# A change to a kernel

A Trainium2 kernel in raw Bass for eight cores. Each change is traced through the code before it is run; then its result is given, and at the end why.

## The inputs

From the reference program:

~~~python
D_MODEL = 2048
BATCH = 16
SEQ = 2048
DEPTH = 2
D_MIX = D_MODEL
GROUP_DIM = 128
N_GROUPS = D_MIX // GROUP_DIM
MLA_WIDTH = D_MIX // 2
V_HEAD_DIM = 128
MLA_HEADS = MLA_WIDTH // V_HEAD_DIM
QK_NOPE_DIM = 128
QK_ROPE_DIM = 64
Q_LORA_RANK = 512
KV_LORA_RANK = 512
ROPE_THETA = 10000.0
Q_BLOCK = 128
CONF_WIDTH = D_MIX // 4
CONF_KERNEL = 31
SC_WIDTH = D_MIX - MLA_WIDTH - CONF_WIDTH
SC_KERNEL = 3
D_FF = 256 * ((8 * D_MODEL // 3 + 255) // 256)
IN_WIDTH = Q_LORA_RANK + KV_LORA_RANK + QK_ROPE_DIM + 2 * CONF_WIDTH + 3 * SC_WIDTH
RMS_EPS = 1e-6
LN_EPS = 1e-5
kernel_name = "hymba_mla_conformer_shortconv_macaron"
def setup_inputs(seed: int = 0) -> dict:
    key = jax.random.key(seed)
    ks = jax.random.split(key, 24)
    f32 = jnp.float32
    L = DEPTH
    def w(k, shape, fan_in):
        return jax.random.normal(k, shape, f32) * (fan_in ** -0.5)
    def gain(k, shape):
        return 1.0 + 0.02 * jax.random.normal(k, shape, f32)
    def small(k, shape):
        return 0.02 * jax.random.normal(k, shape, f32)
    return {
        "x": jax.random.normal(ks[0], (BATCH, SEQ, D_MODEL), f32),
        "ffn1_norm": gain(ks[1], (L, D_MODEL)),
        "ffn1_w_gate": w(ks[2], (L, D_MODEL, D_FF), D_MODEL),
        "ffn1_w_up": w(ks[3], (L, D_MODEL, D_FF), D_MODEL),
        "ffn1_w_down": w(ks[4], (L, D_FF, D_MODEL), D_FF),
        "mix_norm": gain(ks[5], (L, D_MODEL)),
        "w_in": w(ks[6], (L, D_MODEL, IN_WIDTH), D_MODEL),
        "q_norm": gain(ks[7], (L, Q_LORA_RANK)),
        "w_uq": w(ks[8], (L, Q_LORA_RANK, MLA_HEADS * (QK_NOPE_DIM + QK_ROPE_DIM)), Q_LORA_RANK),
        "kv_norm": gain(ks[9], (L, KV_LORA_RANK)),
        "w_ukv": w(ks[10], (L, KV_LORA_RANK, MLA_HEADS * (QK_NOPE_DIM + V_HEAD_DIM)), KV_LORA_RANK),
        "conf_dw_w": w(ks[11], (L, CONF_KERNEL, CONF_WIDTH), CONF_KERNEL),
        "conf_dw_b": small(ks[12], (L, CONF_WIDTH)),
        "conf_ln_g": gain(ks[13], (L, CONF_WIDTH)),
        "conf_ln_b": small(ks[14], (L, CONF_WIDTH)),
        "sc_w": w(ks[15], (L, SC_KERNEL, SC_WIDTH), SC_KERNEL),
        "mix_out_norm": gain(ks[16], (L, N_GROUPS, GROUP_DIM)),
        "w_o": w(ks[17], (L, D_MIX, D_MODEL), D_MIX),
        "ffn2_norm": gain(ks[18], (L, D_MODEL)),
        "ffn2_w_gate": w(ks[19], (L, D_MODEL, D_FF), D_MODEL),
        "ffn2_w_up": w(ks[20], (L, D_MODEL, D_FF), D_MODEL),
        "ffn2_w_down": w(ks[21], (L, D_FF, D_MODEL), D_FF),
        "final_norm": gain(ks[22], (D_MODEL,)),
    }
~~~

## The kernel

This version passes the check below. Parts that the changes do not touch are left out, as marked.

~~~python
import numpy as np
from contextlib import ExitStack
import concourse.bass as bass
import concourse.mybir as mybir
from concourse.bass_utils import run_bass_kernel_spmd
F32 = mybir.dt.float32
BF16 = mybir.dt.bfloat16
ALU = mybir.AluOpType
AF = mybir.ActivationFunctionType
D = 2048
KC = 16
DFF = 5632
FC = 44
NPART = 4
FPP = 11
T = 512
H = 8
NS = 6
NH = 5
NHO = 2
RMS_EPS = 1e-6
LN_EPS = 1e-5
SCALE = float(192 ** -0.5)
NPL = 220
LAG = 6
MM = 0.216
KINDS = {
    'g1': (44, 2048), 'u1': (44, 2048), 'd1': (64, 1408),
# ... lines 29 to 35 stand in the diff
        self.nc = nc
        self.stack = stack
        self.h = dict(pe=nc.tensor, act=nc.scalar, dve=nc.vector, pool=nc.gpsimd, sp=nc.sync)
        self.cnt = {}
        self.sem = {}
        self.semkey = {}
        self.seen = {e: {} for e in self.h}
        self.res = {}
# ... lines 44 to 58 left out
    def _wait(self, eng, stamp):
        sem, key, val, peng = stamp
        if peng == eng:
            if eng == 'pe':
                return
        if val <= 0 or self.seen[eng].get(key, 0) >= val:
            return
        self.h[eng].wait_ge(sem, val)
        self.nwait += 1
        self.seen[eng][key] = val
    def _deps(self, eng, reads, writes):
        need = {}
        def add(stamp):
            k = stamp[1]
            if k not in need or need[k][2] < stamp[2]:
                need[k] = stamp
# ... lines 75 to 85 left out
        for s in need.values():
            self._wait(eng, s)
# ... lines 88 to 98 left out
    def op(self, eng, name, kw, reads=(), writes=()):
# ... lines 100 to 105 left out
    def mm(self, groups, reads=(), writes=()):
        self._deps('pe', reads, writes)
        ins = None
        for out, pairs, start, stop in groups:
            n = len(pairs)
            for i, (l, r) in enumerate(pairs):
                ins = self.nc.tensor.matmul(out, l, r, start=(start and i == 0), stop=(stop and i == n - 1))
                self.ninst += 1
        self.cnt['pe'] += 1
        ins.then_inc(self.sem['pe'], 1)
        self._commit(self._stamp('pe'), 'pe', reads, writes)
    def dma(self, q, out, in_, reads=(), writes=(), semname='d', serialize=True, commit=True):
        ds = self.dsem.get(semname)
        if ds is None:
            ds = [self._newsem(semname), 0]
            self.dsem[semname] = ds
        if serialize and ds[1] > 0:
            self._wait(q, (ds[0], semname, ds[1], 'dma'))
        self._deps(q, reads, writes)
        ins = self.h[q].dma_start(out=out, in_=in_)
        ds[1] += 16
        ins.then_inc(ds[0], 16)
        self.ninst += 1
        stamp = (ds[0], semname, ds[1], 'dma')
        if commit:
            self._commit(stamp, 'dma:' + semname, reads, writes)
        return stamp
    def wait_all_dma(self, eng):
        for name, ds in self.dsem.items():
            if ds[1] > 0:
                self._wait(eng, (ds[0], name, ds[1], 'dma'))
class Step:
    __slots__ = ('loads', 'fn', 'w', 'rel')
    def __init__(self, fn, loads=(), w=0.0, rel=None):
        self.loads = list(loads)
        self.fn = fn
        self.w = w
        self.rel = [x for x in self.loads if x[0] == 'w'] if rel is None else rel
# ... lines 144 to 166 left out
def build(nL, nS, S):
# ... lines 168 to 170 left out
    NV = nS * NT
    NPAR = nL * NPL + 16
    xT = nc.dram_tensor("xT", [NV * KC * 128, T], F32, kind="ExternalInput").ap()
# ... lines 174 to 186 left out
    par_d = nc.dram_tensor("par", [128, NPAR], F32, kind="ExternalInput").ap()
    cst_d = nc.dram_tensor("cst", [128, S], F32, kind="ExternalInput").ap()
    msk_d = nc.dram_tensor("msk", [128, 128], F32, kind="ExternalInput").ap()
    dmat_d = nc.dram_tensor("dmat", [128, 128], F32, kind="ExternalInput").ap()
    with ExitStack() as stack:
# ... lines 192 to 196 left out
        sgt = sb("sgt", [128, 2, T], F32)
        slots = sb("slots", [128, NS, 2048], BF16)
        par = sb("par_sb", [128, NPAR], F32)
        ones = sb("ones", [128, 128], BF16)
        mask = sb("mask", [128, 128], BF16)
        dmat = sb("dmat_sb", [128, 128], F32)
# ... lines 203 to 208 left out
        rsM = sb("rsM", [128, T], F32)
        rsS = sb("rsS", [128, T], F32)
        smb = sb("smb", [128, 4, T], BF16)
        accP = sb("accP", [128, T], F32)
# ... lines 213 to 220 left out
        accL = sb("accL", [128, T], F32)
# ... lines 222 to 230 left out
        ps = stack.enter_context(nc.psum_tensor("ps", [128, 8, 512], F32))
# ... lines 232 to 259 left out
        sch = Sched(nc, stack)
        rot = {}
        def nxt(name, n):
            v = rot.get(name, 0)
            rot[name] = v + 1
            return v % n
        def bankM():
            return nxt('M', 3)
        def bankA():
            return 4 + nxt('A', 4)
        def tmp():
            i = nxt('T', 3)
            return tmpt[:, i, :], ('tmp', i)
        def act(out, in_, func, reads, writes, **kw):
            sch.op('act', 'activation', dict(out=out, in_=in_, func=func, **kw), reads, writes)
        def tt(out, in0, in1, op, reads, writes, eng='dve'):
            sch.op(eng, 'tensor_tensor', dict(out=out, in0=in0, in1=in1, op=op), reads, writes)
        def stt(out, in0, scalar, in1, op0, op1, reads, writes):
            sch.op('dve', 'scalar_tensor_tensor',
                   dict(out=out, in0=in0, scalar=scalar, in1=in1, op0=op0, op1=op1), reads, writes)
        def ts(out, in0, s1, s2, op0, op1, reads, writes):
            kw = dict(out=out, in0=in0, scalar1=s1, scalar2=s2, op0=op0)
            if s2 is not None:
                kw['op1'] = op1
            sch.op('dve', 'tensor_scalar', kw, reads, writes)
        def pc(c):
# ... lines 286 to 291 stand in the diff
        def wload(kind, l, idx):
            nsl, W = KINDS[kind]
# ... lines 294 to 299 stand in the diff
                def wb():
# ... lines 301 to 318 stand in the diff
            sch.dma('pool', out=hin[:, i, :], in_=hd[buf][r0:r0 + 128, :],
                    reads=[('hd', buf, v, kc)], writes=[('hin', i)], semname="hin%d" % i)
            return i
        def hok(buf, v, kc):
            return buf == 'x' or (buf, v, kc) in produced
        def hstore(buf, v, kc, i):
            r0 = (v * KC + kc) * 128
            sch.dma('pool', out=hd[buf][r0:r0 + 128, :], in_=hout[:, i, :],
                    reads=[('hout', i)], writes=[('hd', buf, v, kc)], semname="hout%d" % i)
            produced.add((buf, v, kc))
        def sumsq(src, skey, acc, akey, first):
            sk = skey if isinstance(skey, list) else [skey]
            if first:
                act(acc[:, :], src, AF.Square, sk, [akey])
            else:
                i = nxt('sqt', 2)
                act(sqt[:, i, :], src, AF.Square, sk, [('sqt', i)])
                tt(acc[:, :], acc[:, :], sqt[:, i, :], ALU.add, [akey, ('sqt', i)], [akey])
        def fin1(acc, akey, i):
            act(smb[:, i, :], acc[:, :], AF.Copy, [akey], [('smb', i)])
        def rstd_from(ps_ap, pkey, out_ap, okey, scale, eps):
            act(lnt[:, :], ps_ap, AF.Ln, [pkey], ['lnt'], scale=scale, bias=eps)
            act(out_ap, lnt[:, :], AF.Exp, ['lnt'], [okey], scale=-0.5)
        def fin2(bank, rs, rkey, i):
            sch.mm([(ps[:, bank, :], [(ones[:, :], smb[:, i, :])], True, True)],
                   reads=[('smb', i), 'ones'], writes=[('ps', bank)])
            rstd_from(ps[:, bank, :], ('ps', bank), rs[:, :], rkey, 1.0 / D, RMS_EPS)
        def rs_store(buf, v, rs, rkey):
            sch.dma('pool', out=rsd[buf][v * 128:(v + 1) * 128, :], in_=rs[:, :],
                    reads=[rkey], writes=[('rsd', buf, v)], semname="rst_" + buf)
        def rs_load(buf, v, rs, rkey):
            assert ('rsd', buf, v) in sch.res, (buf, v)
            sch.dma('pool', out=rs[:, :], in_=rsd[buf][v * 128:(v + 1) * 128, :],
                    reads=[('rsd', buf, v)], writes=[rkey], semname="rld_" + str(rkey))
        xkM = [('xnM', kc) for kc in range(KC)]
        xkS = [('xnS', kc) for kc in range(KC)]
        class FFN:
            def __init__(self, which, l, s, t):
                self.which, self.l, self.s, self.t = which, l, s, t
                self.v = s * NT + t
                self.k = ('g1', 'u1', 'd1') if which == 1 else ('g2', 'u2', 'd2')
# ... lines 360 to 367 left out
            def prep(self):
                st = []
                v = self.v
                if self.src == 'x':
                    for kc in range(KC):
                        st.append(Step(lambda i, kc=kc: sumsq(hin[:, i, :], ('hin', i), accP, 'accP', kc == 0),
                                       [('h', 'x', v, kc)]))
                    st.append(Step(lambda: fin1(accP, 'accP', 0)))
                    st.append(Step(lambda: None))
                    st.append(Step(lambda: fin2(bankM(), rsM, 'rsM', 0)))
                else:
                    st.append(Step(lambda: rs_load(self.src, v, rsM, 'rsM')))
                    st.append(Step(lambda: None))
                rs, rk = rsM, 'rsM'
                for kc in range(KC):
                    def f(i, kc=kc):
                        stt(xnM[:, kc, :], hin[:, i, :], pc(self.gcol + kc), rs[:, :], ALU.mult, ALU.mult,
                            [('hin', i), rk, 'par'], [('xnM', kc)])
                    st.append(Step(f, [('h', self.src, v, kc)]))
                return st
            def gu(self):
                st = []
                gk, uk, dk = self.k
                for f in range(FC):
                    box = {}
                    def g(sl, f=f, box=box):
                        b = bankM()
                        box['g'] = b
                        sch.mm([(ps[:, b, :], [(slots[:, sl, kc * 128:(kc + 1) * 128], xnM[:, kc, :])
                                               for kc in range(KC)], True, True)],
                               reads=[('slot', sl)] + xkM, writes=[('ps', b)])
                        gi = f % 2
                        act(sgt[:, gi, :], ps[:, b, :], AF.Tanh, [('ps', b)], [('sg', gi)], scale=0.5)
                        stt(sgt[:, gi, :], sgt[:, gi, :], 1.0, ps[:, b, :], ALU.add, ALU.mult,
                            [('ps', b), ('sg', gi)], [('sg', gi)])
                    def u(sl, f=f, box=box):
                        b = bankM()
                        sch.mm([(ps[:, b, :], [(slots[:, sl, kc * 128:(kc + 1) * 128], xnM[:, kc, :])
                                               for kc in range(KC)], True, True)],
                               reads=[('slot', sl)] + xkM, writes=[('ps', b)])
                        gi = f % 2
                        tt(actb[:, f, :], ps[:, b, :], sgt[:, gi, :], ALU.mult,
                           [('ps', b), ('sg', gi)], [('act', f)])
                    st.append(Step(g, [('w', gk, self.l, f)], 16 * MM))
                    st.append(Step(u, [('w', uk, self.l, f)], 16 * MM))
                return st
            def dn(self):
                st = []
                gk, uk, dk = self.k
                for dc in range(KC):
                    box = {}
                    for q in range(NPART):
                        def d(sl, *hi, dc=dc, q=q, box=box):
# ... lines 421 to 423 left out
                            sch.mm([(ps[:, b, :], [(slots[:, sl, i * 128:(i + 1) * 128], actb[:, q * FPP + i, :])
                                                   for i in range(FPP)], q == 0, q == NPART - 1)],
                                   reads=[('slot', sl)] + [('act', q * FPP + i) for i in range(FPP)],
                                   writes=[('ps', b)])
                            if q == NPART - 1:
                                i = hi[0]
                                if self.final:
                                    ba, bk = big[dc]
                                    stt(ba, ps[:, b, :], 0.25, hin[:, i, :], ALU.mult, ALU.add,
                                        [('ps', b), ('hin', i)], bk)
                                    sumsq(ba, bk, accM, 'accM', dc == 0)
                                    return
                                o = nxt('hout', NHO)
                                stt(hout[:, o, :], ps[:, b, :], 0.25, hin[:, i, :], ALU.mult, ALU.add,
                                    [('ps', b), ('hin', i)], [('hout', o)])
                                sumsq(hout[:, o, :], ('hout', o), accM, 'accM', dc == 0)
                                hstore(self.dst, self.v, dc, o)
                        ld = [('w', dk, self.l, q * 16 + dc)]
                        if q == NPART - 1:
                            ld.append(('h', self.src, self.v, dc))
                        st.append(Step(d, ld, FPP * MM))
                return st
            def post(self):
                st = [Step(lambda: fin1(accM, 'accM', 1))]
                st.append(Step(lambda: None))
                st.append(Step(lambda: fin2(bankM(), rsM, 'rsM', 1)))
                if self.final:
                    fcol = nL * NPL
                    for kc in range(KC):
                        def f(kc=kc):
                            ba, bk = big[kc]
                            stt(ba, ba, pc(fcol + kc), rsM[:, :], ALU.mult, ALU.mult, bk + ['rsM', 'par'], bk)
                            r0 = (self.v * KC + kc) * 128
                            sch.dma('sp', out=outT[r0:r0 + 128, :], in_=ba, reads=bk, semname="fin%d" % (kc % 8))
                        st.append(Step(f))
                elif not self.last:
                    st.append(Step(lambda: rs_store(self.dst, self.v, rsM, 'rsM')))
                else:
                    fcol = nL * NPL
                    for kc in range(KC):
                        def f(i, kc=kc):
                            o = nxt('hout', NHO)
                            stt(hout[:, o, :], hin[:, i, :], pc(fcol + kc), rsM[:, :], ALU.mult, ALU.mult,
                                [('hin', i), 'rsM', 'par'], [('hout', o)])
                            hstore('out', self.v, kc, o)
                        st.append(Step(f, [('h', self.dst, self.v, kc)]))
                return st
        class Joint:
            last = False
# ... lines 473 to 505 stand in the diff
                            def f(kc=kc, z=z, xn=xn, xk=xk):
                                a, k = self.xbuf(z, kc)
                                stt(xn[:, kc, :], a, pc(self.gcol + kc), rsM[:, :], ALU.mult, ALU.mult,
                                    k + ['rsM', 'par'], [(xk, kc)])
                            st.append(Step(f))
                        else:
                            def f(i, kc=kc, xn=xn, xk=xk):
                                stt(xn[:, kc, :], hin[:, i, :], pc(self.gcol + kc), rsM[:, :], ALU.mult, ALU.mult,
                                    [('hin', i), 'rsM', 'par'], [(xk, kc)])
                            st.append(Step(f, [('h', 'x', v, kc)]))
                return st
            def xbuf(self, z, kc):
                if z == 0:
                    return actf[:, kc * T:(kc + 1) * T], [('act', 2 * kc), ('act', 2 * kc + 1)]
                return big[kc]
            def ab(self, z, f):
                if z == 0:
                    return actb[:, f, :], ('act', f)
                return act2[f]
# ... lines 525 to 550 stand in the diff
            def dn(self):
                st = []
                for dc in range(KC):
                    bb = (4 + 2 * (dc % 2), 5 + 2 * (dc % 2))
                    for q in range(NPART):
                        def d(sl, *hi, dc=dc, q=q, bb=bb):
                            for z in range(2):
                                b = bb[z]
                                ks = [self.ab(z, q * FPP + i) for i in range(FPP)]
                                sch.mm([(ps[:, b, :], [(slots[:, sl, i * 128:(i + 1) * 128], ks[i][0])
                                                       for i in range(FPP)], q == 0, q == NPART - 1)],
                                       reads=[('slot', sl)] + [k for _, k in ks], writes=[('ps', b)])
                                if q == NPART - 1:
                                    i = hi[z]
                                    o = nxt('hout', NHO)
                                    stt(hout[:, o, :], ps[:, b, :], 0.25, hin[:, i, :], ALU.mult, ALU.add,
                                        [('ps', b), ('hin', i)], [('hout', o)])
                                    sumsq(hout[:, o, :], ('hout', o), (accM, accS)[z], ('accM', 'accS')[z], dc == 0)
                                    hstore('a', self.v[z], dc, o)
                        ld = [('w', 'd1', self.l, q * 16 + dc)]
                        if q == NPART - 1:
                            ld += [('h', 'x', self.v[0], dc), ('h', 'x', self.v[1], dc)]
                        st.append(Step(d, ld, 2 * FPP * MM))
                return st
            def post(self):
                st = []
                for z in range(2):
                    st.append(Step(lambda z=z: fin1((accM, accS)[z], ('accM', 'accS')[z], 1 + z)))
                for z in range(2):
                    st.append(Step(lambda z=z: fin2(3, rsM, 'rsM', 1 + z)))
                    st.append(Step(lambda z=z: rs_store('a', self.v[z], rsM, 'rsM')))
                return st
        rsG = rsGt[:, :]
        def group_norm_a(src, skey):
            i = nxt('sqb', 3)
            act(sqb[:, i, :], src, AF.Square, [skey], [('sqb', i)])
            return i
        def group_norm_b(i, src, skey, yc, gcol, eps=RMS_EPS):
            sch.mm([(ps[:, 3, :], [(ones[:, :], sqb[:, i, :])], True, True)],
                   reads=[('sqb', i), 'ones'], writes=[('ps', 3)])
            rstd_from(ps[:, 3, :], ('ps', 3), rsG, 'rsG', 1.0 / 128, eps)
            stt(yT[:, yc, :], src, pc(gcol), rsG, ALU.mult, ALU.mult,
                [skey, 'rsG', 'par'], [('xnS', yc)])
        def mix_steps(l, s, t):
# ... lines 595 to 600 left out
            def bg(n):
                for _ in range(min(n, len(bgq))):
                    bgq.pop(0)()
            def add(fn, loads=(), n=0, rel=None):
                if n:
                    def g(*a):
                        fn(*a)
                        bg(n)
                    st.append(Step(g, loads, 0.0, rel))
                else:
                    st.append(Step(fn, loads, 0.0, rel))
            def a0():
                sch.dma('pool', out=cs[:, :], in_=cst_d[:, g0:g0 + T], writes=['cs'], semname='tab')
                rs_load('a', v, rsS, 'rsS')
                if t == 0:
                    sch.op('dve', 'memset', dict(ap=uh[:, :, :], constant=0.0), [], [('uh', j) for j in range(4)])
                    sch.op('dve', 'memset', dict(ap=mh[:, :, :], constant=0.0), [], [('mh', j) for j in range(4)])
            add(a0)
            for k2 in range(KC // 2):
                def f(i0, i1, k2=k2):
                    for i, kc in ((i0, 2 * k2), (i1, 2 * k2 + 1)):
# ... lines 622 to 627 stand in the diff
                         True, True)], reads=[('slot', sl)] + xkS, writes=[('ps', b)])
                return b
            def conv_tap(k, j):
                wcol = base + 56 + j * 31 + k
                if k == 0:
                    ts(cacc[:, j, :], ubuf[:, j, 0:T], pc(wcol), pc(base + 180 + j), ALU.mult, ALU.add,
                       [('ub', j), 'par'], [('cacc', j)])
                else:
                    stt(cacc[:, j, :], ubuf[:, j, k:k + T], pc(wcol), cacc[:, j, :], ALU.mult, ALU.add,
                        [('ub', j), ('cacc', j), 'par'], [('cacc', j)])
            for j in range(4):
# ... lines 639 to 641 left out
                def fg(sl, j=j, box=box):
# ... lines 643 to 645 left out
                    act(ta, ps[:, b, :], AF.Tanh, [('ps', b)], [tk], scale=0.5)
                    sch.op('dve', 'tensor_copy', dict(out=ubuf[:, j, 0:30], in_=uh[:, j, 0:30]), [('uh', j)], [('ub', j)])
                    stt(ubuf[:, j, 30:30 + T], ta, 1.0, ps[:, a, :], ALU.add, ALU.mult,
# ... lines 649 to 654 left out
            def latent(idx0, gcol, dst):
                for j in range(4):
                    def f(sl, j=j):
                        b = win(sl)
                        act(c32[:, j, :], ps[:, b, :], AF.Copy, [('ps', b)], ckeys(j))
                        sumsq(ps[:, b, :], ('ps', b), accL, 'accL', j == 0)
                        if j == 3:
                            fin1(accL, 'accL', 2)
                    add(f, [('w', 'win', l, idx0 + j)], 2)
                def f2():
                    sch.mm([(ps[:, 3, :], [(ones[:, :], smb[:, 2, :])], True, True)],
                           reads=[('smb', 2), 'ones'], writes=[('ps', 3)])
                    rstd_from(ps[:, 3, :], ('ps', 3), rsG, 'rsG', 1.0 / 512, RMS_EPS)
                    for j in range(4):
                        stt(cn[:, dst, j, :], c32[:, j, :], pc(gcol + j), rsG, ALU.mult, ALU.mult,
                            ckeys(j) + ['rsG', 'par'], [('cn', dst, j)])
# ... lines 671 to 673 left out
            def kr1(sl):
                b = win(sl)
                pa, pk = tmp()
                tt(pa, ps[:, b, :], cs[:, :], ALU.mult, [('ps', b), 'cs'], [pk])
# ... lines 678 to 680 left out
            f2k = latent(4, base + 52, 1)
            def kr2():
                pa, pk = box8['p']
                b = bankA()
                sch.mm([(ps[:, b, :], [(dmat[:, :], pa)], True, True)], reads=[pk, 'dmat'], writes=[('ps', b)])
                act(krT[:, g0:g0 + T], ps[:, b, :], AF.Copy, [('ps', b)], [('kr', t)])
            add(kr2, (), 2)
            add(f2k, (), 2)
            for j in range(4):
# ... lines 690 to 695 left out
                def fx(sl, j=j, box=box):
# ... lines 697 to 699 left out
                    tt(mbuf[:, 2:2 + T], ps[:, b, :], ca, ALU.mult, [('ps', b), ck], ['mb'])
# ... lines 701 to 703 left out
                    ts(a2, mbuf[:, 0:T], pc(wc), None, ALU.mult, None, ['mb', 'par'], [a2k])
                    stt(a2, mbuf[:, 1:1 + T], pc(wc + 1), a2, ALU.mult, ALU.add, ['mb', a2k, 'par'], [a2k])
                    stt(a2, mbuf[:, 2:2 + T], pc(wc + 2), a2, ALU.mult, ALU.add, ['mb', a2k, 'par'], [a2k])
                    box['a2'] = (a2, a2k)
                def fb(sl, j=j, box=box):
                    b = win(sl)
                    a2, a2k = box['a2']
                    tt(c32[:, j, :], ps[:, b, :], a2, ALU.mult, [('ps', b), a2k], ckeys(j))
# ... lines 712 to 735 left out
            def proj(h):
                i = h % 2
                r0 = (par2 * H + h) * 128
                box = {}
                def p0(sl):
                    if t > 0:
                        sch.dma('pool', out=Kb[i][:, 0:g0], in_=kscr[r0:r0 + 128, 0:g0],
                                reads=[('kd', par2, h, x) for x in range(t)], writes=kkeys(i, 0, g0),
                                semname="kl%d" % i)
                        sch.dma('pool', out=Vb[i][:, 0:g0], in_=vscr[r0:r0 + 128, 0:g0],
                                reads=[('vd', par2, h, x) for x in range(t)], writes=vkeys(i, 0, g0),
                                semname="vl%d" % i)
# ... lines 748 to 757 left out
                def p2(sl):
# ... lines 759 to 762 left out
                    if t < NT - 1:
                        sch.dma('pool', out=kscr[r0:r0 + 128, g0:g0 + T], in_=Kb[i][:, g0:g0 + T],
                                reads=kkeys(i, g0, g0 + T), writes=[('kd', par2, h, t)], semname="ks%d" % i)
                def p3():
# ... lines 767 to 772 left out
                    if t < NT - 1:
                        sch.dma('pool', out=vscr[r0:r0 + 128, g0:g0 + T], in_=Vb[i][:, g0:g0 + T],
                                reads=vkeys(i, g0, g0 + T), writes=[('vd', par2, h, t)], semname="vs%d" % i)
# ... lines 776 to 819 left out
            def ln_steps():
                mean = accS
                def c0():
# ... lines 823 to 827 left out
                def c1():
                    sch.mm([(ps[:, 3, :], [(ones[:, :], smb[:, 2, :])], True, True)],
                           reads=[('smb', 2), 'ones'], writes=[('ps', 3)])
                    ts(mean[:, :], ps[:, 3, :], 1.0 / 512, None, ALU.mult, None, [('ps', 3)], ['accS'])
                    for j in range(4):
                        sumsq(cacc[:, j, :], ('cacc', j), accL, 'accL', j == 0)
                    fin1(accL, 'accL', 2)
                def c3():
                    sch.mm([(ps[:, 3, :], [(ones[:, :], smb[:, 2, :])], True, True)],
                           reads=[('smb', 2), 'ones'], writes=[('ps', 3)])
                    ta, tk = tmp()
                    tt(ta, mean[:, :], mean[:, :], ALU.mult, ['accS'], [tk])
                    stt(ta, ps[:, 3, :], 1.0 / 512, ta, ALU.mult, ALU.subtract, [('ps', 3), tk], [tk])
                    for j in range(4):
                        tt(cacc[:, j, :], cacc[:, j, :], mean[:, :], ALU.subtract, [('cacc', j), 'accS'], [('cacc', j)])
                    rstd_from(ta, tk, rsG, 'rsG', 1.0, LN_EPS)
                    for j in range(4):
                        tt(cacc[:, j, :], cacc[:, j, :], rsG, ALU.mult, [('cacc', j), 'rsG'], [('cacc', j)])
                add(c0)
# ... lines 847 to 851 left out
                for j in range(4):
                    box = {}
                    def c4(j=j, box=box):
                        ts(cacc[:, j, :], cacc[:, j, :], pc(base + 184 + j), pc(base + 188 + j), ALU.mult, ALU.add,
                           [('cacc', j), 'par'], [('cacc', j)])
                        ta, tk = tmp()
                        act(ta, cacc[:, j, :], AF.Tanh, [('cacc', j)], [tk], scale=0.5)
                        stt(cacc[:, j, :], ta, 1.0, cacc[:, j, :], ALU.add, ALU.mult, [tk, ('cacc', j)], [('cacc', j)])
# ... lines 860 to 867 left out
            for ix in range(len(flat)):
                h, kb = flat[ix]
                if kb == 3 and late:
                    add(late.pop(0), (), 2)
# ... lines 872 to 875 left out
                def fl(ix=ix, h=h, box=box):
                    PV(ix)
                    sch.mm([(ps[:, 3, :], [(ones[:, :], smb[:, 3, :])], True, True)],
                           reads=[('smb', 3), 'ones'], writes=[('ps', 3)])
                    act(lnt[:, :], ps[:, 3, :], AF.Ln, [('ps', 3)], ['lnt'])
                    act(r2e[:, :], lnt[:, :], AF.Exp, ['lnt'], ['r2e'], scale=-1.0)
                    S_(ix + 2)
                    tt(r2e[:, :], ps[:, 6 + h % 2, :], r2e[:, :], ALU.mult, [('ps', 6 + h % 2), 'r2e'], ['r2e'])
# ... lines 884 to 899 left out
            for dc in range(KC):
                def fo(sl, i, dc=dc):
                    b = bankA()
                    sch.mm([(ps[:, b, :], [(slots[:, sl, kc * 128:(kc + 1) * 128], yT[:, kc, :]) for kc in range(KC)],
                             True, True)], reads=[('slot', sl)] + ykeys, writes=[('ps', b)])
                    o = nxt('hout', NHO)
                    tt(hout[:, o, :], ps[:, b, :], hin[:, i, :], ALU.add, [('ps', b), ('hin', i)], [('hout', o)])
                    sumsq(hout[:, o, :], ('hout', o), accS, 'accS', dc == 0)
                    hstore('b', v, dc, o)
                add(fo, [('w', 'wo', l, dc), ('h', 'a', v, dc)])
            add(lambda: fin1(accS, 'accS', 2))
            add(lambda: None)
            add(lambda: fin2(3, rsS, 'rsS', 2))
# ... lines 913 to 921 stand in the diff
        units = [(l, s, t) for l in range(nL) for s in range(nS) for t in range(NT)]
        N = len(units)
        lag = min(LAG, NV - 2)
        npair = 2 if lag >= 4 else 1
        order = [('J', p) for p in range(npair)] + [(1, u) for u in range(2 * npair, lag)]
        for u in range(N):
            if u + lag < N:
                order.append((1, u + lag))
            order.append((2, u))
        ffns = [Joint(0, 2 * u, 2 * u + 1, u == 0) if w == 'J' else FFN(w, *units[u]) for w, u in order]
# ... lines 932 to 938 stand in the diff
            start[order[n]] = len(M)
            gu = F.gu()
            k0 = 2
            M += gu[:k0 - 1]
            M += spread(gu[k0 - 1:], post, 0.0, 0.4 if len(post) > 8 else 0.08)
            dns[order[n]] = len(M)
            dn = F.dn()
            pr = ffns[n + 1].prep() if n + 1 < len(ffns) else []
            M += spread(dn, pr, 0.08, 0.92)
            end[order[n]] = len(M)
# ... lines 949 to 951 left out
        M += post
        for p in range(npair):
            for u in (2 * p, 2 * p + 1):
                start[(1, u)], end[(1, u)] = start[('J', p)], end[('J', p)]
        cum = [0.0]
        for s_ in M:
            cum.append(cum[-1] + s_.w)
        after = [[] for _ in M]
        def at(x):
            return bisect(cum, x)
        def place(steps, a, b):
            n = len(steps)
            for j, s_ in enumerate(steps):
                after[min(len(M) - 1, at(a + (b - a) * (j + 0.5) / n))].append(s_)
        def cast_step(kind, l, i0):
            nsl, W = KINDS[kind]
            n = min(CAST_N, nsl - i0)
            def f():
                sch._wait('pool', pes[max(0, len(pes) - 14)])
                r0 = (l * nsl + i0) * 128
                st_ = sch.dma('pool', out=wdst[kind][r0:r0 + n * 128, :], in_=wsrc[kind][r0:r0 + n * 128, :],
                              semname="cast%d" % nxt('cast', 7), commit=False)
                for i in range(n):
                    wready[(kind, l, i0 + i)] = st_
            return Step(f)
        def casts(kinds, l):
            ls = [[cast_step(k, l, i0) for i0 in range(0, KINDS[k][0], CAST_N)] for k in kinds]
# ... lines 979 to 984 left out
        UW = (2 * FC * KC + NPART * KC * FPP) * MM
        a0 = cum[end[('J', npair - 1)]] + 30.0
        z0 = cum[dns[(2, N - 2)]] - 4.0
        lo = a0
        wst, wnd = {}, {}
        for u in range(N):
            lo = max(lo, cum[end[(1, u)]] + 30.0)
            hi = min(a0 + (z0 - a0) * (u + 1) / N, cum[dns[prv[(2, u)]]] - 4.0)
            wst[u], wnd[u] = lo, hi
            assert hi - lo > 0.4 * UW, (u, lo, hi)
# ... lines 995 to 1002 stand in the diff
                  cum[start[(1, u0)]] - 0.5 * UW)
            place(mixk(l), cum[start[(1, u0)]] - 0.5 * UW, wst[u0] - 0.5 * UW)
            place(f2k(l), cum[start[(1, u0)]], cum[start[(2, u0)]] - 0.5 * UW)
        for u in range(N):
            place(mix_steps(*units[u]), wst[u], wnd[u])
        plan = []
        marks = set(v_ for k_, v_ in enumerate(sorted(set(start.values()))) if k_ % 6 == 0)
        for i, s_ in enumerate(M):
            if i in marks:
                plan.append(Step(sch.new_epoch))
# ... lines 1013 to 1017 left out
                (seqW if x[0] == 'w' else seqH).append(x)
        st8 = dict(w=0, h=0, uw=0, uh=0)
        gotW, gotH = [], []
        pos = {id(x): n for n, x in enumerate(seqW)}
        freed = [False] * len(seqW)
        def pump():
            while st8['h'] < len(seqH) and st8['h'] - st8['uh'] < NH and hok(*seqH[st8['h']][1:]):
                gotH.append(hload(*seqH[st8['h']][1:]))
                st8['h'] += 1
# ... lines 1027 to 1032 stand in the diff
            pes.append(sch._stamp('pe'))
            args = []
            for x in s_.loads:
                if x[0] == 'w':
                    assert iw < len(gotW), x
                    args.append(gotW[iw])
                    iw += 1
                else:
# ... lines 1041 to 1045 left out
            for x in s_.rel:
                freed[pos[id(x)]] = True
            while st8['uw'] < len(seqW) and freed[st8['uw']]:
# ... lines 1049 to 1056 left out
def _slotify_down(W):
    nl = W.shape[0]
    a = W.reshape(nl, NPART, FPP, 128, KC, 128).transpose(0, 1, 4, 3, 2, 5)
# ... lines 1060 to 1064 left out
def prep_shared(inp, nL, S):
# ... lines 1066 to 1084 left out
    NPAR = nL * NPL + 16
    par = np.zeros((128, NPAR), np.float32)
    def colsD(v):
        return v.reshape(KC, 128).T
    for l in range(nL):
        b = l * NPL
        par[:, b:b + 16] = colsD(f('ffn1_norm')[l])
        par[:, b + 16:b + 32] = colsD(f('mix_norm')[l])
        par[:, b + 32:b + 48] = colsD(f('ffn2_norm')[l])
        par[:, b + 48:b + 52] = f('q_norm')[l].reshape(4, 128).T
        par[:, b + 52:b + 56] = f('kv_norm')[l].reshape(4, 128).T
        cw = f('conf_dw_w')[l]
        for j in range(4):
            par[:, b + 56 + j * 31:b + 56 + (j + 1) * 31] = cw[:, j * 128:(j + 1) * 128].T
        par[:, b + 180:b + 184] = f('conf_dw_b')[l].reshape(4, 128).T
        par[:, b + 184:b + 188] = f('conf_ln_g')[l].reshape(4, 128).T
        par[:, b + 188:b + 192] = f('conf_ln_b')[l].reshape(4, 128).T
        sw = f('sc_w')[l]
        for j in range(4):
            par[:, b + 192 + j * 3:b + 192 + (j + 1) * 3] = sw[:, j * 128:(j + 1) * 128].T
        par[:, b + 204:b + 220] = f('mix_out_norm')[l].T
    par[:, nL * NPL:nL * NPL + 16] = colsD(f('final_norm'))
    out['par'] = par
# ... lines 1108 to 1113 left out
    out['dmat'] = ((k[:, None] % 64) == (k[None, :] % 64)).astype(np.float32)
    return out
_CACHE = {}
def run(inputs, nL, n_cores, nS, S, core_ids=None, trace=False):
# ... lines 1118 to 1124 left out
    for c in range(n_cores):
        xs = x[c * nS:(c + 1) * nS]
# ... lines 1127 to 1140 left out
~~~

## The check

Each version is built for the chip and then run in the instruction-level simulator with its race detector on. The run must end, and the outputs must be finite and agree with the reference within bounds. A version can fail by a data race, a semaphore race, a deadlock, NaN or inf, wrong values, a read of memory that it has not written, or a refusal by the build. The simulator fills memory that was never written with NaN and refuses most reads of bytes that still belong to an earlier tile.

## Change 1, to the kernel above

~~~diff
--- before.py
+++ after.py
@@ -29,7 +29,7 @@
     'win': (29, 2048), 'uq': (8, 1024), 'ukv': (8, 1024), 'wo': (16, 2048),
     'g2': (44, 2048), 'u2': (44, 2048), 'd2': (64, 1408),
 }
-CAST_N = 4
+CAST_N = 1
 class Sched:
     ENG = ('pe', 'act', 'dve', 'pool')
     def __init__(self, nc, stack):
@@ -286,6 +286,9 @@
             return par[:, c:c + 1]
         wready = {}
         wbq = []
+        pend = set()
+        gates = {}
+        nload = [0]
         pes = []
         produced = set()
         staged = set()
@@ -294,6 +297,8 @@
             si = nxt('slot', NS)
             r0 = (l * nsl + idx) * 128
             if (kind, l, idx) in staged:
+                if nload[0] in gates:
+                    sch._wait('pool', gates[nload[0]])
                 sch.dma('pool', out=slots[:, si, 0:W], in_=wsrc[kind][r0:r0 + 128, :],
                         writes=[('slot', si)], semname="sslot%d" % si)
                 staged.discard((kind, l, idx))
@@ -301,18 +306,21 @@
                     wready[(kind, l, idx)] = sch.dma(
                         'sp', out=wdst[kind][r0:r0 + 128, :], in_=slots[:, si, 0:W],
                         reads=[('slot', si)], semname="wb%d" % (si % 3))
-                wbq.append(wb)
-                if len(wbq) > 3:
-                    wbq.pop(0)()
+                    pend.discard((kind, l, idx))
+                pend.add((kind, l, idx))
+                wbq.append((nload[0] + 3, wb))
             else:
-                while wbq:
-                    wbq.pop(0)()
+                while (kind, l, idx) in pend:
+                    wbq.pop(0)[1]()
                 sch._wait('sp', wready[(kind, l, idx)])
                 sch.dma('sp', out=slots[:, si, 0:W], in_=wdst[kind][r0:r0 + 128, :],
                         writes=[('slot', si)], semname="slot%d" % si)
+            nload[0] += 1
+            while wbq and wbq[0][0] <= nload[0]:
+                wbq.pop(0)[1]()
             return si
         def wok(kind, l, idx):
-            return (kind, l, idx) in staged or (kind, l, idx) in wready or len(wbq) > 0
+            return (kind, l, idx) in staged or (kind, l, idx) in wready or (kind, l, idx) in pend
         def hload(buf, v, kc):
             i = nxt('hin', NH)
             r0 = (v * KC + kc) * 128
@@ -473,33 +481,35 @@
             def __init__(self, l, va, vb, first):
                 self.l, self.v, self.first = l, (va, vb), first
                 self.gcol = l * NPL
-            def prep(self):
+                self.xs = {}
+            def xload(self, z):
+                v = self.v[z]
+                for kc in range(KC):
+                    r0 = (v * KC + kc) * 128
+                    a, k = self.xbuf(z, kc)
+                    self.xs[z] = sch.dma('sp', out=a, in_=xT[r0:r0 + 128, :], writes=k,
+                                         semname="x%d_%d" % (z, kc), serialize=False)
+            def prep(self, zs=(0, 1)):
                 st = []
                 XN = ((xnM, 'xnM'), (xnS, 'xnS'))
-                for z in range(2):
-                    v = self.v[z]
-                    if self.first:
-                        def ld(z=z, v=v):
-                            for kc in range(KC):
-                                r0 = (v * KC + kc) * 128
-                                a, k = self.xbuf(z, kc)
-                                sch.dma('sp', out=a, in_=xT[r0:r0 + 128, :], writes=k, semname="x%d" % (kc % 8))
-                        st.append(Step(ld))
-                for z in range(2):
+                for z in zs:
                     v = self.v[z]
                     for kc in range(KC):
                         if self.first:
                             def f(kc=kc, z=z):
                                 a, k = self.xbuf(z, kc)
-                                sumsq(a, k, accP, 'accP', kc == 0)
+                                sumsq(a, k, (accP, accL)[z], ('accP', 'accL')[z], kc == 0)
                             st.append(Step(f))
                         else:
                             st.append(Step(lambda i, kc=kc: sumsq(hin[:, i, :], ('hin', i), accP, 'accP', kc == 0),
                                            [('h', 'x', v, kc)]))
-                    st.append(Step(lambda: fin1(accP, 'accP', 0)))
-                    if not self.first:
+                    if self.first:
+                        st.append(Step(lambda z=z: fin1((accP, accL)[z], ('accP', 'accL')[z], 2 * z)))
+                        st.append(Step(lambda z=z: fin2(3, rsM, 'rsM', 2 * z)))
+                    else:
+                        st.append(Step(lambda: fin1(accP, 'accP', 0)))
                         st.append(Step(lambda: None))
-                    st.append(Step(lambda: fin2(3, rsM, 'rsM', 0)))
+                        st.append(Step(lambda: fin2(3, rsM, 'rsM', 0)))
                     xn, xk = XN[z]
                     for kc in range(KC):
                         if self.first:
@@ -525,26 +535,42 @@
             def gu(self):
                 st = []
                 XN = ((xnM, xkM), (xnS, xkS))
-                for f in range(FC):
+                def part(sl, z, f, up, fine):
+                    xn, xk = XN[z]
+                    b = nxt('J', 8)
+                    pairs = [(slots[:, sl, kc * 128:(kc + 1) * 128], xn[:, kc, :]) for kc in range(KC)]
+                    if fine:
+                        for kc in range(KC):
+                            sch.mm([(ps[:, b, :], [pairs[kc]], kc == 0, kc == KC - 1)],
+                                   reads=[('slot', sl), xk[kc]], writes=[('ps', b)])
+                    else:
+                        sch.mm([(ps[:, b, :], pairs, True, True)], reads=[('slot', sl)] + xk, writes=[('ps', b)])
+                    if up:
+                        a, k = self.ab(z, f)
+                        tt(a, ps[:, b, :], sgt[:, z, :], ALU.mult, [('ps', b), ('sg', z)], [k])
+                    else:
+                        act(sgt[:, z, :], ps[:, b, :], AF.Tanh, [('ps', b)], [('sg', z)], scale=0.5)
+                        stt(sgt[:, z, :], sgt[:, z, :], 1.0, ps[:, b, :], ALU.add, ALU.mult,
+                            [('ps', b), ('sg', z)], [('sg', z)])
+                NF = 3 if self.first else 0
+                if self.first:
+                    held = []
+                    lds = [('w', ('g1', 'u1')[j % 2], self.l, j // 2) for j in range(2 * NF)]
+                    for j in range(2 * NF):
+                        def one(sl, j=j):
+                            held.append(sl)
+                            part(sl, 0, j // 2, j % 2, j == 0)
+                        st.append(Step(one, [lds[j]], 16 * MM, rel=[]))
+                    st += self.prep((1,))
+                    for j in range(2 * NF):
+                        st.append(Step(lambda j=j: part(held[j], 1, j // 2, j % 2, j == 0), [], 16 * MM, rel=[lds[j]]))
+                for f in range(NF, FC):
                     def g(sl, f=f):
                         for z in range(2):
-                            xn, xk = XN[z]
-                            b = nxt('J', 8)
-                            sch.mm([(ps[:, b, :], [(slots[:, sl, kc * 128:(kc + 1) * 128], xn[:, kc, :])
-                                                   for kc in range(KC)], True, True)],
-                                   reads=[('slot', sl)] + xk, writes=[('ps', b)])
-                            act(sgt[:, z, :], ps[:, b, :], AF.Tanh, [('ps', b)], [('sg', z)], scale=0.5)
-                            stt(sgt[:, z, :], sgt[:, z, :], 1.0, ps[:, b, :], ALU.add, ALU.mult,
-                                [('ps', b), ('sg', z)], [('sg', z)])
+                            part(sl, z, f, 0, False)
                     def u(sl, f=f):
                         for z in range(2):
-                            xn, xk = XN[z]
-                            b = nxt('J', 8)
-                            sch.mm([(ps[:, b, :], [(slots[:, sl, kc * 128:(kc + 1) * 128], xn[:, kc, :])
-                                                   for kc in range(KC)], True, True)],
-                                   reads=[('slot', sl)] + xk, writes=[('ps', b)])
-                            a, k = self.ab(z, f)
-                            tt(a, ps[:, b, :], sgt[:, z, :], ALU.mult, [('ps', b), ('sg', z)], [k])
+                            part(sl, z, f, 1, False)
                     st.append(Step(g, [('w', 'g1', self.l, f)], 32 * MM))
                     st.append(Step(u, [('w', 'u1', self.l, f)], 32 * MM))
                 return st
@@ -622,6 +648,8 @@
                         stt(xnS[:, kc, :], hin[:, i, :], pc(base + 16 + kc), rsS[:, :], ALU.mult, ALU.mult,
                             [('hin', i), 'rsS', 'par'], [('xnS', kc)])
                 add(f, [('h', 'a', v, 2 * k2), ('h', 'a', v, 2 * k2 + 1)])
+            add(lambda: None)
+            add(lambda: None)
             def win(sl):
                 b = bankA()
                 sch.mm([(ps[:, b, :], [(slots[:, sl, kc * 128:(kc + 1) * 128], xnS[:, kc, :]) for kc in range(KC)],
@@ -913,9 +941,9 @@
             add(lambda: rs_store('b', v, rsS, 'rsS'))
             return st
         sch.op('dve', 'memset', dict(ap=ones[:, :], constant=1.0), [], ['ones'])
-        sch.dma('pool', out=par[:, :], in_=par_d[:, :], writes=['par'], semname='c0')
+        sch.dma('act', out=par[:, :], in_=par_d[:, :], writes=['par'], semname='c0')
         sch.dma('pool', out=mask[:, :], in_=msk_d[:, :], writes=['mask'], semname='c1')
-        sch.dma('pool', out=dmat[:, :], in_=dmat_d[:, :], writes=['dmat'], semname='c2')
+        sch.dma('act', out=dmat[:, :], in_=dmat_d[:, :], writes=['dmat'], semname='c2')
         for l in range(nL):
             c0 = l * NPL + 56
             ts(par[:, c0:c0 + 124], par[:, c0:c0 + 124], 0.5, None, ALU.mult, None, ['par'], ['par'])
@@ -932,7 +960,7 @@
         for k in ('g1', 'u1', 'd1'):
             for idx in range(KINDS[k][0]):
                 staged.add((k, 0, idx))
-        M = list(ffns[0].prep())
+        M = list(ffns[0].prep((0,)))
         start, dns, end, prv = {}, {}, {}, {}
         post = []
         for n, F in enumerate(ffns):
@@ -995,8 +1023,8 @@
             lo = hi
         mixk = lambda l: casts(('win',), l) + casts(('uq', 'ukv'), l) + casts(('wo',), l)
         f2k = lambda l: casts(('g2', 'u2'), l) + casts(('d2',), l)
-        place(mixk(0), 0.2 * a0, 0.6 * a0)
-        place(f2k(0), 0.55 * a0, cum[start[(2, 0)]] - 0.5 * UW)
+        place(mixk(0), 0.5 * a0, 0.85 * a0)
+        place(f2k(0), 0.8 * a0, cum[start[(2, 0)]] - 0.5 * UW)
         for l in range(1, nL):
             u0 = l * NV
             place(casts(('g1', 'u1'), l) + casts(('d1',), l), cum[start[(2, u0 - NV)]] - 0.7 * UW,
@@ -1027,6 +1055,12 @@
             while st8['w'] < len(seqW) and st8['w'] - st8['uw'] < NS and wok(*seqW[st8['w']][1:]):
                 gotW.append(wload(*seqW[st8['w']][1:]))
                 st8['w'] += 1
+        J0 = ffns[0]
+        J0.xload(0)
+        gates[0] = J0.xs[0]
+        sch._wait('sp', J0.xs[0])
+        J0.xload(1)
+        gates[2] = J0.xs[1]
         iw = ih = 0
         for s_ in plan:
             pump()
~~~

### Trace

1. Hunks in order.
- `CAST_N` 4 to 1: one 128-row slice per cast DMA; `wdst`, `wready`, the seven `cast%d` semaphores.
- New `pend`, `gates`, `nload`.
- `wload`: pool gate waits at loads 0 and 2; each write-back is tagged with a load number; `wok` looks in `pend`.
- `Joint`: `xload` on `sp`, with 32 semaphores `x0_0..x1_15`; `prep(zs)`; `accL`, `smb[2]` for z=1.
- `gu`: `part`, and an initial phase of 6 held slots, banks by `nxt('J', 8)`.
- `mix_steps`: two empty steps.
- `par` and `dmat` are loaded from `act`.
- `M` starts with `prep((0,))`; casts of layer 0 move later; `xload` calls precede the plan loop.

2. Casts. With `n = min(1, nsl - i0)`, each DMA copies rows r0..r0+127 and sets one `wready` entry. Layer 0 has 29+8+8+16 = 61 mix casts and 44+44+64 = 152 for g2/u2/d2. Can two casts on one semaphore meet one wait? `serialize` makes pool wait for the previous total on that name before the next issue, so value V always means the V/16-th DMA landed. For two layers there are 213+365 = 578 casts, about 83 per semaphore, so about 1328 at the end. A slot semaphore takes more loads than that, so no new magnitude appears.

3. Are casts emitted before their loads? For NV = 8, `UW` = (1408+704)*0.216 = 456. Two joints make 1825, so `a0` is about 1855. `mixk(0)` ends at 0.85*a0 = 1577, and the first mix step is at 1855 or later. `f2k(0)` runs from 1484 to start of (2,0), 1825+3*456 = 3193, less 228. Both windows are forward and close before use.

4. Write-back queue. Load n (value of `nload` before the increment) enqueues threshold n+3; after load n+2 is issued `nload` is n+3 and it pops. The slot is rewritten by load n+6. First trips: after loads 0,1,2, wb 0 goes; after load 5, wb 3; wb 4 and 5 go with loads 6 and 7. Load 6 overwrites slot 0, whose wb was emitted four loads earlier with `reads=[('slot', si)]`, so a write-after-read wait exists. Non-staged loads also increment `nload`, so the distance holds across the switch.

5. Could a bf16 weight be read back before its write-back? A reload takes the `else` branch; `while ... in pend` pops until its own wb has run, then `sch._wait('sp', wready[...])`. The wb's `pend.discard` ends the loop. The queue is FIFO with rising thresholds, so a pending item is in it. The Trainium skill's DMA page ("DMA: Bandwidth & Descriptors") says only the full completion count shows that data landed; this waits for exactly that stamp. Closed.

6. Gates. `xload(0)` is emitted, then `sp` waits for `xs[0]`, then `xload(1)`. Pool waits for `xs[0]` at load 0 and `xs[1]` at load 2. The stamp is only that of kc=15; does anything take it as proof for the other 15? The gates only delay. Consumers go through keys: `sumsq(a, k, ...)` reads `k`, whose last writer is semaphore `x0_kc` itself. `serialize=False` is harmless, since each name carries one DMA. `sp` waits on nothing from pool before `xload(1)`, so there is no cycle. All waits concern operations already emitted, and each queue executes in emitted order, so no later cycle forms either.

7. `xload` memory. z=0 goes to `actf[:, kc*T:(kc+1)*T]`, 2048 bytes, keys act 2kc and 2kc+1, each 1024 bytes of bf16. z=1 goes to `big[kc]`. It is called once each for J0, whose `first` is true, before any step of the plan. Source and destination are F32, legal on `sp`.

8. The held phase. j=0..5 loads g1/u1 of f=0,1,2 into slots 0..5, with `rel=[]`. `NS` = 6, so the pump holds at six. Do later steps need a seventh before a release? `prep((1,))` for `first` has no loads, and the next steps take `held[j]` with loads `[]`. Each releases `lds[j]`; `pos` is keyed by `id(x)`, and `Step` copies lists but keeps the same tuples, so the id matches. After the z=1 step j=0, slot 0 frees and load 6 is emitted behind that matmul's read of the slot. The first shared step f=3 needs load 6, present since the pump runs at every step. Mix steps, which also load weights, start at `a0` or later. The last held step, j=5, releases slot 5. No assertion is met.

9. Banks. z=0 uses 0..5; z=1 uses 6,7,0,1,2,3. `fin2(3,...)` for z=1 falls between, on bank 3, last read by the DVE multiply of j=3; key `('ps', 3)` orders it. For the fine form, 16 calls have start at kc=0 and stop at kc=15, emitted without another matmul between them, so the accumulation group is whole. The PSUM page of the Trainium skill says the first matmul of a group clears the bits of its bank and the rest add; only one group is open in that bank here.

10. `sgt`. z=0: g(f) writes `sgt[0]`, u(f) reads it, then g(f+1). z=1 likewise on `sgt[1]`. j alternates g,u, and `up` = j%2 matches. Outputs z=0 f=0..2 go to `actb` 0..2, over x of z=0 kc=0,1, already consumed by the z=0 `stt`; keys order the overwrite. z=1 outputs go to `act2[f]`, first written after all of `prep((1,))`, the same relation between `big` readers and `act2` writers as the old order.

11. Is x of z=1 in `big` clobbered by the z=0 parts? They write `actb`, `sgt` and PSUM. In the final FFN `big[dc]` is written while `actb` is still being read by later dc, so the two have to be disjoint. `accL` is its own `sb` tensor; the lines building `big` and `act2` are left out, so aliasing with it cannot be excluded from the text, but its separate declaration and separate key point away from it.

12. `fin1(..., 2*z)` uses `smb` 0 and 2; index 2 is next used in `post`, keyed. `rsM` is rewritten for z=1 after the z=0 `stt` reads, keyed. For J1 the non-first branch keeps the old content and order: accP, `smb[0]`, empty step, fin2.

13. `par` and `dmat` on `act`: both F32 to F32. The DMA page makes casting SWDGE-only; `mask`, the casting one, stays on pool. The DVE `ts` on `par` waits through its key; `kr2` reads `dmat` by key.

14. Empty mix steps: `Step(lambda: None)` has no loads. `place` spreads n+2 steps, none before `wst[u]`, which is at least 30 after the end of (1,u). The joint's `post` of 6 steps spreads over 0.08 of a gu of 304, about 24, so `rs_load` still finds its store.

15. Semaphores: slot 6, sslot 6, wb 3, hin 5, hout 2, cast 7, fin 8, x 32, rst/rld 5, KV 8, tab and c 4 give 86, plus engine ones for six epochs. That is under the 256 on the core, of which some are reserved. `new_epoch` is left out; no new kind of stamp is given to it.

16. Weighing. No fault was found on the printed lines. The riskiest new access is the write-back reading a held or soon reused slot, closed by `while wbq and wbq[0][0] <= nload[0]` at distance 3 against a reuse distance of 6. Second is the use of `accL` beside `big`, which rests partly on lines left out. The forecast is a pass.

Verdict before the run: it passes the check (chance of passing: 87 in 100).

### Result

The version passed the check. It also gave the right result on a Trainium2 chip.

## Why change 1 passed

A near version failed with a semaphore race:

~~~text
SemaphoreRace: Activation (I-105) waits for semaphore $107 x0_0 >= 16, which can be met by SP (I-51) (incremented it to 16) and also by SP (I-55) (incremented it to 32): on hardware the wait may pass after either.
~~~

From that version to this one:

~~~diff
--- before.py
+++ after.py
@@ -489,5 +489,5 @@
                     a, k = self.xbuf(z, kc)
                     self.xs[z] = sch.dma('sp', out=a, in_=xT[r0:r0 + 128, :], writes=k,
-                                         semname="x%d_%d" % (z, kc % 4), serialize=False)
+                                         semname="x%d_%d" % (z, kc), serialize=False)
             def prep(self, zs=(0, 1)):
                 st = []
@@ -1059,4 +1059,5 @@
         J0.xload(0)
         gates[0] = J0.xs[0]
+        sch._wait('sp', J0.xs[0])
         J0.xload(1)
         gates[2] = J0.xs[1]
~~~

The place most easily broken was the early load of x. `xload` issues 16 DMAs per z on `sp` with `serialize=False`, so nothing makes one finish before the next starts. `semname="x%d_%d" % (z, kc)` gives each its own semaphore. The key of each chunk then carries the stamp 16 on a semaphore that only one DMA ever increments, and `xload` runs once per z, for `J0` alone.

The near version used `kc % 4`. Chunks 0, 4, 8 and 12 then shared `x0_0`. The message names Activation I-105 waiting for `x0_0 >= 16`, which SP I-51 (to 16) or I-55 (to 32) can meet. These are likely chunks 0 and 4, and the reader likely the first `AF.Square` of `sumsq`. On the chip the wait could pass on a mix of increments from both while chunk 0 was incomplete; no chip run of that version is shown.

The diff also adds `sch._wait('sp', J0.xs[0])`. That line is not the repair of this race: it stands after all 16 DMAs of `xload(0)`, so it orders none of them against each other, and both increments in the message fall on `x0_0`, which only `xload(0)` uses. It only holds back `xload(1)`.

The deciding rule comes from the message and from the DMA page of the Trainium skill: two DMAs in flight on one semaphore can fill each other's count, so transfers in flight together need separate semaphores where a reader waits for less than their total. The other reused names keep `serialize=True`, which makes the issuing queue wait for the earlier total first.

The trace in hindsight. The forecast was right. Step 6 decided it: it noted that each key's last writer is its own `x0_kc` semaphore and that "each name carries one DMA". Step 16 ranked the write-back distance first and did not name this point as the riskiest, though step 6 had closed it.

The sums of 578 casts, `UW` 456 and 86 semaphores recount.

Step 11 rested on the unprinted lines that build `big` and `act2`, and step 15 on the unprinted body of `new_epoch`. The pass settles both doubts for this input: no harmful aliasing appeared and the semaphores fitted.

To carry over. When a change issues several DMAs with `serialize=False`, check that no two of them in flight share a semaphore on which a reader waits for an intermediate count. Apply the name's format to every index, including any modulus.
